# A change to a kernel

A Trainium2 kernel in raw Bass. Each change is traced through the code before it is run; then its result is given, and at the end why.

## The inputs

From the reference program:

~~~python
D_MODEL = 1024
BATCH = 1
SEQ = 256
DEPTH = 1
CTX_LEN = 256
GRID_W = 64
D_MIX = D_MODEL
RW_WIDTH = D_MIX // 2
RW_HEAD = 64
RW_HEADS = RW_WIDTH // RW_HEAD
DECAY_LORA = 64
AAA_LORA = 64
MLA_WIDTH = D_MIX - RW_WIDTH
MLA_HEADS = 8
QK_NOPE = 64
QK_ROPE = 32
QK_DIM = QK_NOPE + QK_ROPE
V_HEAD = MLA_WIDTH // MLA_HEADS
Q_LORA = 384
KV_LORA = 256
AXIS_DIM = QK_ROPE // 2
ROPE_THETA = 10000.0
Q_BLOCK = 128
NORM_EPS = 1e-6
LNX_EPS = 64e-5
ATTN_SCALE = QK_DIM ** -0.5
N_SHIFT = 3 * RW_WIDTH + 2 * DECAY_LORA + 2 * AAA_LORA
MLA_LAT = Q_LORA + KV_LORA + QK_ROPE
D_IN = N_SHIFT + RW_WIDTH + MLA_LAT + MLA_WIDTH
SPLITS = (N_SHIFT, N_SHIFT + RW_WIDTH, N_SHIFT + RW_WIDTH + MLA_LAT)
DEPTH_2 = 2
CHUNK = 64
SSM_WIDTH = D_MODEL // 4
SSM_GROUP = 16
SSM_GROUPS = SSM_WIDTH // SSM_GROUP
SSM_STATE = 64
GMLP_WIDTH = D_MODEL // 4
GMLP_HEADS = 4
GMLP_HEAD_DIM = GMLP_WIDTH // GMLP_HEADS
GMLP_WINDOW = 128
DIFF_WIDTH = D_MODEL // 2
DIFF_HEADS = 4
CONV_WIDTH = 3
def setup_inputs(seed=0):
    out = dict(first_inputs(seed))
    for name, value in second_inputs(seed + 1).items():
        if name != "x":
            out[name + "_2"] = value
    return out
def setup_inputs(seed=0):
    import zlib
    import numpy as np
    out = dict(_drawn_inputs(seed))
    spreads = {}
    factors = {'rw_w2': 8.0,
     'rw_a0': 7.277,
     'rw_kk': 5.737,
     'rw_ka': 6.059,
     'rw_lnx_g': 4.962,
     'rw_lnx_b': 8.0,
     'mla_q_norm_g': 8.0,
     'mla_kv_norm_g': 8.0,
     'mla_w_uq': 2.908,
     'ssm_a_re_2': 64.0,
     'ssm_a_im_2': 29.216,
     'ssm_log_dt_2': 29.504,
     'ssm_b_re_2': 40.856,
     'ssm_b_im_2': 43.128,
     'ssm_c_re_2': 40.608,
     'ssm_c_im_2': 41.2,
     'ssm_b_glu_2': 43.393,
     'gmlp_v_g_2': 5.746,
     'gmlp_b_s_2': 5.228,
     'q_norm_g_2': 4.509,
     'k_norm_g_2': 4.938,
     'subln_g_2': 4.937,
     'ffn_norm_g_2': 3.231,
     'conv_b_2': 3.173}
    for name, (base, spread) in spreads.items():
        noise = np.random.default_rng([zlib.crc32(name.encode()), seed]).standard_normal(out[name].shape)
        drawn = base * np.exp(spread * noise) if base else spread * noise
        out[name] = jnp.asarray(drawn.astype(out[name].dtype))
    for name, factor in factors.items():
        out[name] = (out[name] * factor).astype(out[name].dtype)
    return out
~~~

## The kernel

This version passes the check below. Parts that the changes do not touch are left out, as marked.

~~~python
from contextlib import ExitStack
from itertools import count as count_from
import math
import numpy as np
import concourse.bass as bass
from concourse import mybir
ALU = mybir.AluOpType
ACT = mybir.ActivationFunctionType
F32 = mybir.dt.float32
AX_X = mybir.AxisListType.X
MUL, ADD, SUB, MAX, POW = ALU.mult, ALU.add, ALU.subtract, ALU.max, ALU.pow
P = 128
D = 1024
SEQ = 256
KD = D // P
RW, HEAD, HEADS = 512, 64, 8
RB = RW // P
# ... lines 18 to 22 left out
EPS = 1e-6
DECAY = math.exp(-0.5)
DEPTH = 2
SSM, GROUPS, STATE = 256, 16, 64
ST = GROUPS * STATE // P
D_FF = 2816
FB = D_FF // P
PAIRS = 2
UP_TILES = FB // PAIRS
DOWN_K = 4
# ... lines 33 to 41 left out
COLS_1, COLS_2A, COLS_2B = {}, {}, {}
for table, rows in ((COLS_1, (("norm_g", 8), ("mu_prev", 14), ("mu_next", 14), ("w0", 8), ("a0", 8), ("kk", 4), ("ka", 4),
                              ("rk", 4), ("lnx_g", 4), ("lnx_b", 4), ("q_g", 3), ("kv_g", 2), ("ada_b", 24))),
                    (COLS_2A, (("conv01", 88), ("attn_g", 8), ("ffn_g", 8), ("ssm_d", 2), ("b_glu", 2), ("v_g", 2), ("sub_g", 1))),
                    (COLS_2B, (("conv2", 44), ("conv_b", 44), ("a_re", 8), ("a_im", 8)))):
    at = 0
    for name, n in rows:
        table[name] = at
        at += n
# ... lines 51 to 69 stand in the diff
    put("up_incl", (i[:, None] <= i[None, :]).astype(np.float32))
    put("lo_strict", (i[:, None] > i[None, :]).astype(np.float32))
    put("lo_incl", (i[:, None] >= i[None, :]).astype(np.float32))
    put("ident64", np.tile(np.eye(64), (2, 1)))
    put("quad_par", ((i[:, None] // 32) % 2 == np.arange(2)[None, :]).astype(np.float32))
    tok = np.arange(SEQ)
# ... lines 76 to 83 left out
    put("time", np.tile(np.arange(256, dtype=np.float32), (P, 1)))
# ... lines 85 to 95 left out
def weight_tiles(w):
    tiles = []
    def add(name, src, k, cols):
        s = src.rearrange("(k p) n -> p k n", p=P)
        half = (k + 1) // 2
# ... lines 101 to 115 left out
    for l in range(DEPTH):
# ... lines 117 to 120 left out
        for n in range(UP_TILES):
            parts = []
            for half in range(2):
                c0 = half * D_FF + n * PAIRS * P
# ... lines 125 to 131 left out
PROJ = [[("w", 0, 0, 128, 512), ("a", 0, 128, 128, 512), ("g", 0, 256, 128, 256), ("g", 1, 384, 128, 256)],
# ... lines 133 to 139 left out
SHIFTED = [(k, i) for tile in PROJ for k, i, *_ in tile if k in MU_BLOCK]
GATES = [(k, i) for tile in PROJ for k, i, *_ in tile if k in ("g", "gm")]
LATENTS = [(k, i) for tile in PROJ for k, i, *_ in tile if k in ("cq", "ckv", "kr")]
US = {key: n + 1 for n, key in enumerate(SHIFTED)}
# ... lines 144 to 150 stand in the diff
 sine ssq ssq_a ssq_f t64_diag t_inv tables u_theta us var_1 var_a var_f vec_step vg_n vg_rstd vg_var weights_used
 x1 x_again x_in xs xs_a y_cubic y_gelu y_half y_hat y_rstd y_tanh y_var z_f""".split()
def build(nc, w, consts, out):
    tiles = weight_tiles(w)
    index = {name: n for n, (name, _) in enumerate(tiles)}
# ... lines 156 to 164 left out
    with ExitStack() as ctx:
        def sb(name, shape, dt=F32):
            return ctx.enter_context(nc.sbuf_tensor(name, shape, dt))
        con = sb("con", [P, N_CONST])
        ring = sb("ring", [P, RING_1 * SLOT])
        xc = sb("xc", [P, 4, D])
        mixT = sb("mixT", [P, 8, SEQ])
        prm = sb("prm", [P, 104])
        prm2 = sb("prm2", [P, 432])
        small = sb("small", [P, 512])
        NW = 30600
        work = sb("work", [P, NW])
        def take_work(at, *shape):
            n = int(np.prod(shape))
            assert at + n <= NW, (at, n)
            v = work[:, at:at + n]
            if len(shape) > 1:
                names = "abcd"[:len(shape)]
                v = v.rearrange(f"p ({' '.join(names)}) -> p {' '.join(names)}", **{k: m for k, m in zip(names, shape)})
            return v
        def C(name, n=P, rows=P):
            return con[0:rows, CONST[name]:CONST[name] + n]
# ... lines 187 to 190 left out
        S = {n: ctx.enter_context(nc.semaphore(n)) for n in SEMAPHORES}
# ... lines 192 to 196 left out
        def turn(key, pool="short"):
            first, n = (0, 6) if pool == "short" else (6, 2)
            b, use = first + turns[pool] % n, turns[pool] // n
            turns[pool] += 1
            assert key not in place, key
            place[key] = (b, use + 1)
            return bank_free[b], use
        def bank_of(key):
            return bank[place[key][0]]
        def filling(key):
            return bank_full[place[key][0]], 1
        def when_full(key):
            return bank_full[place[key][0]], place[key][1]
        def emptying(key):
            return bank_free[place[key][0]], 1
        def when_empty(key):
            return bank_free[place[key][0]], place[key][1]
# ... lines 214 to 218 left out
        kk = take_work(1024, RB, 512)
# ... lines 220 to 231 left out
        mod_rows = take_work(A0, 2 * D)
        kT = take_work(A0, HEADS, 512)
        gm = take_work(A0 + 4096, RB, SEQ)
        B0 = A0 + 5120
        hT = take_work(B0, KD, 512)
        junk = take_work(B0, D)
        xs = take_work(B0 + 4096, 4, D)
        sqk = take_work(B0 + 4096, RB, 512)
        rn = take_work(28040, 512)
# ... lines 241 to 246 stand in the diff
        U0 = A0 + 11776
        vm = take_work(B0, 4, 512)
        qT = take_work(A0 + 7168, HEADS, SEQ)
# ... lines 250 to 255 left out
        gate_rows = take_work(28552, D)
# ... lines 257 to 326 left out
        def shift_dest(key):
            kind, i = key
# ... lines 329 to 341 left out
        def _(pe):
            mm, tr = nc.tensor.matmul, nc.tensor.transpose
            ident = C("ident")
            used, partly = [0], [0]
            def weights(name, *shape):
# ... lines 347 to 350 left out
                v = slot(n)[:, 0:int(np.prod(shape))]
                return v.rearrange("p (k n) -> p k n", k=shape[0])
            def weights_done(key=None, ins=None):
                if ins is not None:
# ... lines 355 to 401 stand in the diff
                b = bank_of(("hT", k))
# ... lines 403 to 410 stand in the diff
                for kind, i, off, rows, toks in blocks:
# ... lines 412 to 420 stand in the diff
            for c, (sq, blocks, t) in enumerate([(sq_q, 3, 0), (sq_q, 3, 1)] + [(sq_kv, 2, t) for t in range(4)]):
                for k in range(blocks):
                    ins = mm(b[:, c:c + 1], sq[:, k, P * t:P * t + P], C("ones", 1), start=(k == 0), stop=(k == blocks - 1))
# ... lines 424 to 436 left out
            modulation_rows(4)
            modulation_rows(5)
            pe.wait_ge(S["us"], US[("v", 3)])
            for t in range(4):
                pe.wait_ge(*turn(("vtok", t)))
                b = bank_of(("vtok", t))
# ... lines 443 to 449 stand in the diff
                    pe.wait_ge(*turn(("q", t, j)))
                    b = bank_of(("q", t, j))
                    for k in range(3):
                        ins = mm(b[:, 0:e - a], lat_q[:, k, P * t:P * t + P], wt[:, k, a:e], start=(k == 0), stop=(k == 2))
                    ins.then_inc(*filling(("q", t, j)))
            weights_done(("q", 1, 1))
            wt = weights("ukv", 2, 1024)
# ... lines 457 to 471 left out
            for k in range(RB):
                pe.wait_ge(*turn(("kk_x", k)))
                b = bank_of(("kk_x", k))
                mm(b[:, :], C("expand", 512, 8)[:, P * k:P * k + P], rn[0:8, :], start=True, stop=True).then_inc(*filling(("kk_x", k)))
# ... lines 476 to 787 left out
            def project_out(l, name, tag):
                for j in range(2):
                    wt = weights((name, j) if l is None else (name, l, j), KD, 512)
# ... lines 791 to 803 left out
            for l in range(DEPTH):
# ... lines 805 to 816 left out
                wt = weights(("in2", l, 0), KD, 512)
# ... lines 818 to 969 left out
                for n in range(UP_TILES):
                    wt = weights(("up", l, n), 2 * KD, 256)
# ... lines 972 to 986 left out
                for n in range(DOWN_TILES):
                    rows = min(DOWN_K, FB - n * DOWN_K)
                    wt = weights(("down", l, n), rows, 1024)
                    for q in range(rows):
                        k = DOWN_K * n + q
                        pe.wait_ge(S["act_T"], FB * l + k + 1)
# ... lines 993 to 1002 left out
        @block.scalar
        def _(act):
            A = nc.scalar
# ... lines 1006 to 1048 stand in the diff
            sq_done = 0
            for blocks in PROJ:
                for kind, i, off, rows_, toks in blocks:
                    key = (kind, i)
                    act.wait_ge(*when_full(key))
                    b = bank_of(key)
                    if kind in MU_BLOCK:
# ... lines 1056 to 1059 left out
                        src = b[:, 0:toks].rearrange("p (s n) -> p s n", s=segs)
                        A.activation(ubuf[:, shifted % 2, 0:segs, 1:SEQ + 1], src, ACT.Copy)
                        A.activation(shift_dest(key), b[:, 0:toks], ACT.Identity, scale=small[:, 72 + m:73 + m]).then_inc(*emptying(key))
# ... lines 1063 to 1066 left out
                    elif kind in ("g", "gm"):
                        if gated >= 2:
                            act.wait_ge(*when_empty(GATES[gated - 2]))
                        A.activation(gtmp[:, gated % 2, :], b[:, 0:SEQ], ACT.Tanh, scale=0.5).then_inc(S["g_tanh"], 1)
                        gated += 1
                    elif kind == "kr":
                        A.activation(krT[0:32, :], b[0:32, :], ACT.Copy).then_inc(*emptying(key))
# ... lines 1074 to 1077 left out
                    if kind == "v":
                        act.wait_ge(S["kkf"], i + 1)
                        A.activation(sqk[:, i, :], kk[:, i, :], ACT.Square).then_inc(S["kk_sq"], 1)
            for t in range(4):
                act.wait_ge(*when_full(("vtok", t)))
                b = bank_of(("vtok", t))
                A.activation(vtok[:, t, :], b[:, :], ACT.Copy).then_inc(*emptying(("vtok", t)))
            act.wait_ge(S["rstd_lat"], 1)
            for t in range(2):
                for j, (a, e) in enumerate(((0, 480), (480, 768))):
                    act.wait_ge(*when_full(("q", t, j)))
                    b = bank_of(("q", t, j))
                    A.activation(qtok[:, t, a:e], b[:, 0:e - a], ACT.Copy, scale=small[:, 126 + t:127 + t]).then_inc(*emptying(("q", t, j)))
            for t in range(4):
                for j in range(2):
                    act.wait_ge(*when_full(("kv", t, j)))
                    b = bank_of(("kv", t, j))
                    src = b[:, :].rearrange("p (h n) -> p h n", h=4)
                    r = small[:, 128 + t:129 + t]
                    A.activation(vm[:, t, SEQ * j:SEQ * j + SEQ].rearrange("p (h n) -> p h n", h=4), src[:, :, 64:128], ACT.Copy, scale=r)
                    A.activation(ktok[:, t, :].rearrange("p (h n) -> p h n", h=8)[:, 4 * j:4 * j + 4, 0:64], src[:, :, 0:64], ACT.Copy, scale=r).then_inc(*emptying(("kv", t, j)))
# ... lines 1099 to 1103 left out
            for i in range(N + 1):
                if i < N:
# ... lines 1106 to 1109 left out
                    A.activation(prob[:, q, :], b[:, :], ACT.Exp, bias=small[:, 167 + q:168 + q], scale=ATTN_SCALE,
                                       accum_out=small[:, 170 + q:171 + q]).then_inc(*emptying(("s", i)))
# ... lines 1112 to 1246 left out
            for l in range(DEPTH):
# ... lines 1248 to 1319 left out
                def score_weights(n):
# ... lines 1321 to 1325 left out
                    for a, h in enumerate(heads):
                        q = 8 * t + 4 * c + h
                        ins = A.activation(probs[t][:, h, c, :], b[:, keys * a:keys * a + keys], ACT.Exp,
                                           bias=small[:, 16 + q:17 + q], scale=0.125, accum_out=small[:, 32 + q:33 + q])
                    ins.then_inc(*emptying(("ds", l, n)))
                def take_weights(n):
# ... lines 1332 to 1334 left out
                    A.activation(wT2[:, n, :], b[:, :], ACT.Copy).then_inc(*emptying(key))
# ... lines 1336 to 1341 left out
                for j in range(2):
                    act.wait_ge(*when_full(("doT", l, j)))
                    b = bank_of(("doT", l, j))
                    A.activation(mixT[:, 4 + 2 * j:6 + 2 * j, :].rearrange("p a b -> p (a b)"), b[:, :], ACT.Copy, scale=small[:, 366:367]).then_inc(*emptying(("doT", l, j)))
# ... lines 1346 to 1350 left out
                def gelu_part(m):
                    act.wait_ge(S["gelu_in"], FB * l + m + 1)
                    A.activation(ge[:, m % 2, 1, :], ge[:, m % 2, 0, :], ACT.Tanh, scale=GELU_C).then_inc(S["gelu_tanh"], 1)
                for m in range(FB):
                    act.wait_ge(*when_full(("up", l, m)))
                    b = bank_of(("up", l, m))
                    if m >= 2:
                        act.wait_ge(S["act_T"], FB * l + m - 1)
                    A.activation(hp[:, m % 2, :, 2:SEQ + 2], b[:, :].rearrange("p (a n) -> p a n", a=2), ACT.Copy)
                    for half in range(2):
                        ins = A.activation(cv[:, m % 2, half, :], b[:, SEQ * half:SEQ * half + SEQ], ACT.Identity, scale=k2(l, "conv2", 1, FB * half + m),
                                           bias=k2(l, "conv_b", 1, FB * half + m))
# ... lines 1363 to 1367 left out
        def _(vec):
            V = nc.vector
            TS, TT, STT, TC = V.tensor_scalar, V.tensor_tensor, V.scalar_tensor_tensor, V.tensor_copy
            def per(v, n, count):
                return v.rearrange("p (c o) -> p c o", o=1).to_broadcast([P, count, n])
            def rep(v, count):
                return v.rearrange("p (o n) -> p o n", o=1).to_broadcast([P, count, v.shape[1]])
            vec.wait_ge(S["c_tanh"], 1)
# ... lines 1376 to 1397 stand in the diff
            vec.wait_ge(S["vec_step"], next(vec_steps))
            TS(small[:, 88:104], col("w0", 16), 0.5, None, MUL).then_inc(S["vec_step"], 1)
            vec.wait_ge(S["vec_step"], next(vec_steps))
# ... lines 1401 to 1411 stand in the diff
                TT(small[:, 32 + 8 * j:40 + 8 * j], b[:, j, 0:8], col("ada_b", 8), ADD).then_inc(S["vec_step"], 1)
                vec.wait_ge(S["vec_step"], next(vec_steps))
                ins = TT(small[:, 16 + 8 * j:24 + 8 * j], b[:, j, 8:16], col("ada_b", 8, 8), ADD)
            ins.then_inc(*emptying("mod"))
            vec.wait_ge(*when_empty("mod"))
            STT(out=small[:, 16:24], in0=small[:, 16:24], scalar=1.0, in1=col("norm_g", 8), op0=ADD, op1=MUL).then_inc(S["vec_step"], 1)
            vec.wait_ge(S["vec_step"], next(vec_steps))
            ins = STT(out=small[:, 24:32], in0=small[:, 24:32], scalar=1.0, in1=col("norm_g", 8), op0=ADD, op1=MUL)
# ... lines 1420 to 1431 stand in the diff
                    key = (kind, i)
                    if kind in MU_BLOCK:
                        m, segs = MU_BLOCK[kind] + i, toks // SEQ
                        vec.wait_ge(*when_empty(key))
                        dst = shift_dest(key)[:, 0:toks].rearrange("p (s n) -> p s n", s=segs)
                        u = ubuf[:, shifted % 2, 0:segs, :]
                        STT(out=dst, in0=u[:, :, 0:SEQ], scalar=col("mu_prev", 1, m), in1=dst, op0=MUL, op1=ADD).then_inc(S["vec_step"], 1)
                        vec.wait_ge(S["vec_step"], next(vec_steps))
                        STT(out=dst, in0=u[:, :, 2:SEQ + 2], scalar=col("mu_next", 1, m), in1=dst, op0=MUL, op1=ADD).then_inc(S["us"], 1)
                        shifted += 1
                        if kind == "k":
                            vec.wait_ge(S["us"], US[key])
                            TS(kk[:, i, :], kb[:, i, :], col("kk", 1, i), None, MUL).then_inc(S["kkf"], 1)
                    elif kind in ("g", "gm"):
                        vec.wait_ge(*when_full(key))
                        b = bank_of(key)
# ... lines 1448 to 1453 stand in the diff
            vec.wait_ge(S["vec_step"], next(vec_steps))
            TS(small[:, 122:126], b[:, 2:6], 1.0 / KV_LORA, EPS, MUL, ADD).then_inc(*emptying("lat_ssq"))
            def rotate(v, t):
                n = v.shape[1]
                v = v.rearrange("p h (a f n) -> p h a f n", a=2, f=2)
                cs, sn = (C(name, 32)[:, 16 * t:16 * t + 16].rearrange("p (o a n) -> p o a n", o=1, a=2).to_broadcast([P, n, 2, 8]) for name in ("cos_ax", "sin_ax"))
# ... lines 1460 to 1473 left out
            TC(krt, b[:, 0:128].rearrange("p (t n) -> p t n", t=4)).then_inc(*emptying("krt"))
            vec.wait_ge(*when_empty("krt"))
            for t in range(2):
                rotate(krt[:, t:t + 1, :], t).then_inc(S["vec_step"], 1)
                vec.wait_ge(S["vec_step"], next(vec_steps))
# ... lines 1479 to 1486 stand in the diff
            for t in range(4):
                TC(ktok[:, t, :].rearrange("p (h n) -> p h n", h=8)[:, :, 64:96], krt[:, t:t + 1, :].to_broadcast([P, 8, 32])).then_inc(S["k_tok"], 1)
            for t in range(2):
# ... lines 1490 to 1494 left out
            TC(rn[0:8, :], b[0:8, :]).then_inc(*emptying("rn_T"))
            for k in range(RB):
                vec.wait_ge(*when_full(("kk_x", k)))
                b = bank_of(("kk_x", k))
                TT(kk[:, k, :], kk[:, k, :], b[:, :], MUL).then_inc(*emptying(("kk_x", k)))
            for j in range(4):
                vec.wait_ge(*when_full(("qT", j)))
                b = bank_of(("qT", j))
                TC(qT[0:QK, 2 * j:2 * j + 2, :].rearrange("p a b -> p (a b)"), b[0:QK, :]).then_inc(*emptying(("qT", j)))
            for h in range(1, HEADS, 2):
                vec.wait_ge(*when_full(("kT", h)))
                b = bank_of(("kT", h))
                TC(kT[0:QK, h, :], b[0:QK, :]).then_inc(*emptying(("kT", h)))
            N = 2 * HEADS
            def take_o(k):
                vec.wait_ge(*when_full(("o", k)))
                b = bank_of(("o", k))
                STT(out=mixT[:, 4 + k, :], in0=b[:, 0:SEQ], scalar=0.5, in1=gm[:, k, :], op0=MUL, op1=MUL).then_inc(*emptying(("o", k)))
# ... lines 1513 to 1529 left out
            def masked(dst, key, mask):
                vec.wait_ge(*when_full(key))
                b = bank_of(key)
                TT(dst, b[:, :].rearrange("p (a b) -> p a b", a=4), rep(C(mask), 4), MUL).then_inc(*emptying(key))
# ... lines 1534 to 1538 left out
                    ins = V.tensor_tensor_scan(LL[:, k, :], C("ones"), thw[:, k, :], 0.0, MUL, ADD)
# ... lines 1540 to 1600 left out
            def turn_blocks(n):
                if n % 2:
# ... lines 1603 to 1606 left out
                    for q in range(4):
                        rows = slice(32 * q, 32 * q + 32)
                        ins = V.transpose(sq_c[rows, :].rearrange("p (t n) -> p n t", t=32)[:, first_instance(n):first_instance(n) + 8, :], nt_sb[rows, :, rows])
                    ins.then_inc(S["block_T"], 1)
            def invert(p):
# ... lines 1612 to 1624 left out
                for b in (2, 4, 8, 16):
# ... lines 1626 to 1628 left out
                    rows = b if b < 16 else 4
# ... lines 1630 to 1916 left out
            for l in range(DEPTH):
# ... lines 1918 to 2112 left out
                def gate_part(m):
                    vec.wait_ge(S["gelu_tanh"], FB * l + m + 1)
                    p = m % 2
                    STT(out=ge[:, p, 1, :], in0=ge[:, p, 1, :], scalar=1.0, in1=cv[:, p, 0, :], op0=ADD, op1=MUL).then_inc(S["vec_step"], 1)
                    vec.wait_ge(S["vec_step"], next(vec_steps))
                    STT(out=actT[:, m, :], in0=ge[:, p, 1, :], scalar=0.5, in1=cv[:, p, 1, :], op0=MUL, op1=MUL).then_inc(S["act_T"], 1)
# ... lines 2119 to 2143 left out
                    vec.wait_ge(*when_empty(("down", l, q)))
        @block.gpsimd
        def _(pool):
            G = nc.gpsimd
# ... lines 2148 to 2156 stand in the diff
            rsqrt(small[:, 126:132], small[:, 120:126]).then_inc(S["rstd_lat"], 1)
            pool.wait_ge(*when_empty("kk_len"))
            rsqrt(small[:, 256:288], small[:, 256:288]).then_inc(S["kk_rn"], 1)
            off_steps = count_from(1)
            for n in range(8):
# ... lines 2162 to 2164 left out
                if d == 0:
                    if n == 4:
                        pool.wait_ge(*when_empty(("corner", 0)))
                    for q in range(4):
                        rows = slice(32 * q, 32 * q + 32)
                        G.tensor_copy(sq_c[rows, :].rearrange("p (t n) -> p n t", t=32)[:, first_instance(n):first_instance(n) + 8, :], nt_sb[rows, :, rows]).then_inc(S["off_step"], 1)
                        pool.wait_ge(S["off_step"], next(off_steps))
                for half in range(2):
                    lo, hi = 64 * half + 32 * d, 64 * half + 32 * (1 - d)
                    G.tensor_copy(offs[p][lo:lo + 32, il, :, 0:32], nt_sb[lo:lo + 32, :, hi:hi + 32]).then_inc(S["off_step"], 1)
                    pool.wait_ge(S["off_step"], next(off_steps))
                lo, hi = 64 * d, 64 * (1 - d)
                G.tensor_copy(offs[p][lo:lo + 64, il, :, 32:96], nt_sb[lo:lo + 64, :, hi:hi + 64]).then_inc(S["off_made"], 1)
# ... lines 2178 to 2181 left out
            G.memset(small[:, 383:384], 0.0).then_inc(S["y_rstd"], 1)
            def raw_angles(l):
                pool.wait_ge(S["u_theta"], l + 1)
                G.tensor_tensor(ang, small[:, 448:456].rearrange("p (c o) -> p c o", o=1).to_broadcast([P, ST, SEQ]),
                                     C("time", SEQ).rearrange("p (o n) -> p o n", o=1).to_broadcast([P, ST, SEQ]), MUL).then_inc(S["angle_raw"], 1)
# ... lines 2187 to 2189 left out
            for l in range(DEPTH):
# ... lines 2191 to 2194 left out
                for s in range(ST):
# ... lines 2196 to 2199 left out
                    G.tensor_tensor(pr1[:, s % 2, :], g, csc[:, s, 0:2, :].rearrange("p a b -> p (a b)"), MUL).then_inc(S["rotated"], 1)
                    G.tensor_tensor(pr2[:, s % 2, :], g, csc[:, s, 1:3, :].rearrange("p a b -> p (a b)"), MUL).then_inc(S["rotated"], 1)
# ... lines 2202 to 2207 left out
                    rsqrt(small[:, 352 + 4 * t:356 + 4 * t], small[:, 344 + 4 * t:348 + 4 * t]).then_inc(S["d_rstd"], 1)
                pool.wait_ge(*when_empty(("out2", l, 1, 1)))
                pool.wait_ge(S["var_a"], 2 * l + 1)
                rsqrt(small[:, 258:260], small[:, 256:258]).then_inc(S["rstd_a"], 1)
# ... lines 2212 to 2217 stand in the diff
                    count[0] += 1
                def spread(src, rows, n):
                    return src.rearrange("(o n) -> o n", o=1).to_broadcast([rows, n])
                count = [0]
                for c, part in enumerate(("re", "im")):
# ... lines 2223 to 2233 left out
                for q, name in enumerate(("lambda_q1_2", "lambda_q2_2", "lambda_k1_2", "lambda_k2_2")):
                    go(lam_b[:, q, :], spread(w[name][l], P, 64))
                go(ldt_b, spread(w["ssm_log_dt_2"][l], P, 16))
# ... lines 2237 to 2242 stand in the diff
                    sp.wait_ge(*when_empty(("st", 4)))
                    sp.wait_ge(*when_empty(("st", 5)))
                    sp.dma_start(xc[:, 0:2, :], w["x"].rearrange("a (t p) d -> p (a t) d", p=P)).then_inc(S["x_again"], 16)
                if name in ("final_g", ("out", 0)):
                    sp.wait_ge(*when_empty(("st", 2)))
                    sp.wait_ge(*when_empty(("st", 3)))
                if name == ("out", 1):
                    sp.wait_ge(*when_empty(("corner", 1)))
                if replaces[n] is not None:
                    sem, value = released[replaces[n]]
                    sp.wait_ge(sem, value)
                elif slot_of[n] >= RING_1:
                    sp.wait_ge(*when_full(("y", 0)))
                if name[0] == "up" and name[2] == 3 and name[1] + 1 < DEPTH:
                    sp.wait_ge(S["rstd_a"], 2 * name[1] + 1)
                    load_params(name[1] + 1)
                for (a, e), shape, src in parts:
                    dst = slot(n)[:, a:e]
                    if shape:
                        dst = dst.rearrange("p (k n) -> p k n", k=shape[0])
                    sp.dma_start(dst, src).then_inc(slot_full[slot_of[n]], 16)
            for q in range(4):
                sp.wait_ge(*when_empty(("down", DEPTH - 1, q)))
            sp.dma_start(out.rearrange("a (t p) d -> p (a t) d", p=P), xc[:, 0:2, :]).then_inc(S["out_done"], 16)
            sp.wait_ge(S["out_done"], 16)
# ... lines 2268 to 2282 left out
~~~

## The check

Each version is built for the chip and then run in the instruction-level simulator with its race detector on. The run must end, and the outputs must be finite and agree with the reference within bounds. A version can fail by a data race, a semaphore race, a deadlock, NaN or inf, wrong values, a read of memory that it has not written, or a refusal by the build. The simulator fills memory that was never written with NaN and refuses most reads of bytes that still belong to an earlier tile.

## Change 1, to the kernel above

~~~diff
--- before.py
+++ after.py
@@ -51,19 +51,20 @@
     table["all"] = at
 CONST = {}
 at = 0
-for name, n in (("ident", 128), ("half_ones", 128), ("ones", 128), ("up_strict", 128), ("up_incl", 128), ("lo_strict", 128),
+for name, n in (("ident", 128), ("row_sel", 2), ("negpow", 1), ("half_ones", 128), ("ones", 128), ("up_strict", 128), ("up_incl", 128), ("lo_strict", 128),
                 ("lo_incl", 128), ("ident64", 64), ("quad_par", 2), ("cos_ax", 32), ("sin_ax", 32), ("cos_d", 64), ("sin_d", 64),
-                ("time", 256), ("group_par", 128), ("state_par", 2), ("head_sel", 32), ("expand", 512), ("window", 128),
-                ("negpow", 1)):
+                ("time", 256), ("group_par", 128), ("state_par", 2), ("head_sel", 32), ("expand", 512), ("window", 128)):
     CONST[name] = at
     at += n
 N_CONST = at
+N_FIRST = CONST["half_ones"]
 def shape_constants():
     c = np.zeros((P, N_CONST), np.float32)
     i = np.arange(P)
     def put(name, a):
         c[:a.shape[0], CONST[name]:CONST[name] + a.shape[1]] = a
     put("ident", np.eye(P))
+    put("row_sel", (i[:, None] % 32 == np.arange(2)[None, :]).astype(np.float32))
     put("half_ones", (i[:, None] // 64 == i[None, :] // 64).astype(np.float32))
     put("ones", np.ones((P, P)))
     put("up_strict", (i[:, None] < i[None, :]).astype(np.float32))
@@ -144,7 +145,7 @@
 ORDER = ((2, 3, 0, 1), (3, 2, 1, 0))
 SCORES = [(0, (0, 1, 2, 3))] * 2 + [(1, (0, 1))] * 2 + [(1, (2, 3))] * 2
 BLOCK = 32
-SEMAPHORES = """a_bar_sc act_T angle angle_raw b_spread bk_ch block_T bonus_in c0 c_masked c_silu c_tanh consts crow d_bias d_hat
+SEMAPHORES = """a_bar_sc act_T cc_zero first_consts hT_even hT_odd ssq_ctx angle angle_raw b_spread bk_ch block_T bonus_in c0 c_masked c_silu c_tanh consts crow d_bias d_hat
  d_rstd d_var d_w decays derived dt_exp e_made ends g_tanh gelu_in gelu_tanh h0 hp_pads k_tok kk_rn kk_sq kkf
  lam_exp lam_sum lora lw_in m_bias m_prob mix_gmlp mix_rw mix_ssm mod_cols off_made off_step out_done p2_load pads
  params_1 params_2 q_tok qk_rot qk_rstd qk_var rk_used rotated rotated_used rstd_1 rstd_a rstd_f rstd_lat scanned
@@ -241,6 +242,7 @@
         ubuf = take_work(B0 + 8192, 2, 2, 258)
         gtmp = take_work(B0 + 9224, 2, SEQ)
         crow, cth = take_work(B0 + 9736, P), take_work(B0 + 9864, P)
+        cc = take_work(B0 + 10632, KD, 32)
         prow = take_work(B0 + 9992, P)
         prow2 = take_work(B0 + 10120, 4, P)
         lora = take_work(29576, 2, 512)
@@ -355,47 +357,40 @@
                     ins.then_inc(S["weights_used"], 1)
                     partly[0] += 1
                 released.append((bank_full[place[key][0]], place[key][1]) if ins is None else (S["weights_used"], partly[0]))
-            pe.wait_ge(S["consts"], 16)
+            pe.wait_ge(S["first_consts"], 16)
             pe.wait_ge(S["c_silu"], 1)
             pe.wait_ge(*turn("ccol"))
             b = bank_of("ccol")
             tr(b[:, 0:16], crow[0:16, :], ident[0:16, 0:16]).then_inc(*filling("ccol"))
             pe.wait_ge(*when_empty("ccol"))
-            cc = small[:, 0:16].rearrange("p (j k) -> p k j", j=2)
             def modulation_rows(n):
                 wt = weights(("ada", n), KD, 512)
                 pe.wait_ge(*turn(("mod_row", n)))
                 b = bank_of(("mod_row", n))
-                for k in range(KD):
-                    ins = mm(b[0:2, :], cc[:, k, :], wt[:, k, :], start=(k == 0), stop=(k == KD - 1))
+                for half in range(2):
+                    for q in range(4):
+                        k = 2 * q + half
+                        ins = mm(b[32 * q:32 * q + 32, :], cc[:, k, :], wt[:, k, :], start=(half == 0), stop=(half == 1))
                 ins.then_inc(*filling(("mod_row", n)))
                 weights_done(("mod_row", n))
-            def modulation_columns(key, rows, ns):
-                for n in ns:
-                    pe.wait_ge(*when_empty(("mod_row", n)))
-                pe.wait_ge(*turn(key))
+            def modulation_columns(key, rows, n, ns):
+                pe.wait_ge(*when_empty(("mod_row", n)))
+                if n == ns[0]:
+                    pe.wait_ge(*turn(key, "long"))
                 b = bank_of(key)
-                for m in range(4 * len(ns)):
-                    ins = tr(b[:, 2 * m:2 * m + 2], rows[0:2, P * m:P * m + P], ident[0:2, 0:2])
-                ins.then_inc(*filling(key))
+                for m in range(4 * (n - ns[0]), 4 * (n - ns[0]) + 4):
+                    ins = mm(b[:, 2 * m:2 * m + 2], rows[:, P * m:P * m + P], C("row_sel", 2), start=True, stop=True)
+                if n == ns[-1]:
+                    ins.then_inc(*filling(key))
             modulation_rows(0)
             modulation_rows(1)
+            modulation_columns("mod", mod_rows, 0, range(4))
             pe.wait_ge(S["params_1"], 16 * 13)
             pe.wait_ge(*turn("prm"))
             b = bank_of("prm")
             tr(b[:, 0:COLS_1["all"]], prow[0:COLS_1["all"], :], ident[0:COLS_1["all"], 0:COLS_1["all"]]).then_inc(*filling("prm"))
-            pe.wait_ge(S["params_2"], 16 * 24)
-            pe.wait_ge(*turn("prm2"))
-            b = bank_of("prm2")
-            at = 0
-            for l in range(DEPTH):
-                for n, rows in enumerate((COLS_2A["all"], COLS_2B["all"])):
-                    ins = tr(b[:, at:at + rows], prow2[0:rows, 2 * l + n, :], ident[0:rows, 0:rows])
-                    at += rows
-            ins.then_inc(*filling("prm2"))
             modulation_rows(2)
-            modulation_rows(3)
-            modulation_columns("mod", mod_rows, range(4))
+            modulation_columns("mod", mod_rows, 1, range(4))
             pe.wait_ge(S["xs"], 4)
             for k in range(KD):
                 pe.wait_ge(*turn(("hT", k)))
@@ -403,8 +398,9 @@
                 for t in range(4):
                     ins = tr(b[:, P * t:P * t + P], xs[:, t, P * k:P * k + P], ident)
                 ins.then_inc(*filling(("hT", k)))
-            for k in range(KD):
-                pe.wait_ge(*when_empty(("hT", k)))
+            modulation_columns("mod", mod_rows, 2, range(4))
+            modulation_rows(3)
+            modulation_columns("mod", mod_rows, 3, range(4))
             for n, blocks in enumerate(PROJ):
                 width = blocks[-1][2] + blocks[-1][3]
                 wt = weights(("in", n), KD, width)
@@ -412,9 +408,22 @@
                     pe.wait_ge(*turn((kind, i)))
                     b = bank_of((kind, i))
                     for k in range(KD):
+                        if kind == "w":
+                            pe.wait_ge(S[("hT_even", "hT_odd")[k % 2]], k // 2 + 1)
                         ins = mm(b[0:rows, 0:toks], wt[:, k, off:off + rows], hT[:, k, 0:toks], start=(k == 0), stop=(k == KD - 1))
                     ins.then_inc(*filling((kind, i)))
                 weights_done((kind, i))
+                if n == 0:
+                    pe.wait_ge(S["params_2"], 16 * 24)
+                    pe.wait_ge(*turn("prm2"))
+                    b = bank_of("prm2")
+                    at = 0
+                    for l in range(DEPTH):
+                        for j, rows in enumerate((COLS_2A["all"], COLS_2B["all"])):
+                            ins = tr(b[:, at:at + rows], prow2[0:rows, 2 * l + j, :], ident[0:rows, 0:rows])
+                            at += rows
+                    ins.then_inc(*filling("prm2"))
+            pe.wait_ge(S["consts"], 16)
             pe.wait_ge(*when_empty(("kr", 0)))
             pe.wait_ge(*turn("lat_ssq"))
             b = bank_of("lat_ssq")
@@ -443,7 +452,8 @@
                 for k in range(RB):
                     ins = tr(b[:, P * k:P * k + P], vb[:, k, P * t:P * t + P], ident)
                 ins.then_inc(*filling(("vtok", t)))
-            modulation_columns("mod_gate", gate_rows, range(4, 6))
+            for n in range(4, 6):
+                modulation_columns("mod_gate", gate_rows, n, range(4, 6))
             wt = weights("uq", 3, 768)
             for t in range(2):
                 for j, (a, e) in enumerate(((0, 480), (480, 768))):
@@ -1006,43 +1016,34 @@
             for j, name in enumerate(("c", "c_ctx")):
                 src = w[name].rearrange("a (k p) -> (a k) p", p=P) if name == "c" else w[name].rearrange("(k p) -> k p", p=P)
                 act.dma_start(crow[8 * j:8 * j + 8, :], src).then_inc(S["crow"], 16)
-            act.dma_start(con[:, :], consts).then_inc(S["consts"], 16)
+            act.dma_start(con[:, 0:N_FIRST], consts[:, 0:N_FIRST]).then_inc(S["first_consts"], 16)
             for j, name in enumerate(("x", "ctx")):
                 act.dma_start(xc[:, 2 * j:2 * j + 2, :], w[name].rearrange("a (t p) d -> p (a t) d", p=P)).then_inc(S["x_in"], 16)
-            rows = {"norm_g": w["norm_g"][0], "mu_prev": w["shift_mu"][0, 0], "mu_next": w["shift_mu"][0, 1], "w0": w["rw_w0"][0].rearrange("d n -> (d n)"),
-                    "a0": w["rw_a0"][0].rearrange("d n -> (d n)"), "kk": w["rw_kk"][0], "ka": w["rw_ka"][0], "rk": w["rw_rk"][0].rearrange("h n -> (h n)"),
-                    "lnx_g": w["rw_lnx_g"][0], "lnx_b": w["rw_lnx_b"][0], "q_g": w["mla_q_norm_g"][0], "kv_g": w["mla_kv_norm_g"][0],
-                    "ada_b": w["ada_b"][0]}
-            for name, src in rows.items():
-                n = src.shape[0] // P
-                act.dma_start(prow[COLS_1[name]:COLS_1[name] + n, :], src.rearrange("(k p) -> k p", p=P)).then_inc(S["params_1"], 16)
-            for j, name in enumerate(("rw_w2", "rw_a2")):
-                act.dma_start(lora[:, j, :], w[name][0].rearrange("d e n -> (d e) n")).then_inc(S["lora"], 16)
-            for l in range(DEPTH):
-                a, b = prow2[:, 2 * l, :], prow2[:, 2 * l + 1, :]
-                flat = {"attn_g": "attn_norm_g_2", "ffn_g": "ffn_norm_g_2", "ssm_d": "ssm_d_2", "b_glu": "ssm_b_glu_2", "v_g": "gmlp_v_g_2", "sub_g": "subln_g_2"}
-                loads = [(a, COLS_2A["conv01"] + 44 * q, w["conv_w_2"][l, q].rearrange("(k p) -> k p", p=P)) for q in range(2)]
-                loads += [(a, COLS_2A[n], w[full_name][l].rearrange("(k p) -> k p", p=P)) for n, full_name in flat.items()]
-                loads += [(b, COLS_2B["conv2"], w["conv_w_2"][l, 2].rearrange("(k p) -> k p", p=P)),
-                          (b, COLS_2B["conv_b"], w["conv_b_2"][l].rearrange("(k p) -> k p", p=P)),
-                          (b, COLS_2B["a_re"], w["ssm_a_re_2"][l].rearrange("(t g) p -> t (g p)", g=2)),
-                          (b, COLS_2B["a_im"], w["ssm_a_im_2"][l].rearrange("(t g) p -> t (g p)", g=2))]
-                for tile, r, src in loads:
-                    act.dma_start(tile[r:r + src.shape[0], :], src).then_inc(S["params_2"], 16)
             act.wait_ge(S["crow"], 32)
             A.activation(cth[0:16, :], crow[0:16, :], ACT.Tanh, scale=0.5).then_inc(S["c_tanh"], 1)
+            def take_row(n):
+                act.wait_ge(*when_full(("mod_row", n)))
+                b = bank_of(("mod_row", n))
+                A.activation(mod_rows[:, 512 * n:512 * n + 512], b[:, :], ACT.Copy).then_inc(*emptying(("mod_row", n)))
+            take_row(0)
             act.wait_ge(S["x_in"], 32)
-            for t in range(4):
+            for t in range(2):
                 A.activation(junk, xc[:, t, :], ACT.Square, accum_out=small[:, 112 + t:113 + t]).then_inc(S["ssq"], 1)
                 act.wait_ge(S["ssq"], t + 1)
-            act.wait_ge(S["mod_cols"], 1)
+            for n in range(1, 3):
+                take_row(n)
             for k in range(0, KD, 2):
                 act.wait_ge(*when_full(("hT", k)))
                 b = bank_of(("hT", k))
+                A.activation(hT[:, k, :], b[:, :], ACT.Copy).then_inc(*emptying(("hT", k)))
+            take_row(3)
+            act.wait_ge(S["mod_cols"], 1)
+            for k in range(0, KD, 2):
+                act.wait_ge(*when_empty(("hT", k)))
                 for j in range(2):
-                    ins = A.activation(hT[:, k, SEQ * j:SEQ * j + SEQ], b[:, SEQ * j:SEQ * j + SEQ], ACT.Identity,
-                                       bias=small[:, 32 + 8 * j + k:33 + 8 * j + k], scale=small[:, 16 + 8 * j + k:17 + 8 * j + k])
-                ins.then_inc(*emptying(("hT", k)))
+                    h = hT[:, k, SEQ * j:SEQ * j + SEQ]
+                    ins = A.activation(h, h, ACT.Identity, bias=small[:, 32 + 8 * j + k:33 + 8 * j + k], scale=small[:, 16 + 8 * j + k:17 + 8 * j + k])
+                ins.then_inc(S["hT_even"], 1)
             act.wait_ge(S["pads"], 1)
             act.wait_ge(S["c0"], 1)
             shifted = gated = 0
@@ -1376,22 +1377,25 @@
             STT(out=crow[0:16, :], in0=cth[0:16, :], scalar=1.0, in1=crow[0:16, :], op0=ADD, op1=MUL).then_inc(S["c_silu"], 1)
             vec.wait_ge(*when_full("ccol"))
             b = bank_of("ccol")
-            TS(small[:, 0:16], b[:, 0:16], 0.5, None, MUL).then_inc(*emptying("ccol"))
+            vec.wait_ge(S["cc_zero"], 1)
+            TS(cc[:, :, 0:2], b[:, 0:16].rearrange("p (j k) -> p k j", j=2), 0.5, None, MUL).then_inc(*emptying("ccol"))
+            vec.wait_ge(S["x_in"], 32)
+            for t in range(2, 4):
+                STT(out=xs[:, t, :], in0=xc[:, t, :], scalar=1.0, in1=xc[:, t, :], op0=MUL, op1=MUL, accum_out=small[:, 112 + t:113 + t]).then_inc(S["ssq_ctx"], 1)
+            vec.wait_ge(S["ssq_ctx"], 2)
+            vec.wait_ge(S["ssq"], 2)
+            TS(small[:, 116:120], small[:, 112:116], 1.0 / D, EPS, MUL, ADD).then_inc(S["var_1"], 1)
             def take_row(n, dst):
                 vec.wait_ge(*when_full(("mod_row", n)))
                 b = bank_of(("mod_row", n))
-                TC(dst, b[0:2, :]).then_inc(*emptying(("mod_row", n)))
-            take_row(0, mod_rows[0:2, 0:512])
-            take_row(1, mod_rows[0:2, 512:1024])
+                TC(dst, b[:, :]).then_inc(*emptying(("mod_row", n)))
+            vec.wait_ge(S["rstd_1"], 1)
+            for t in range(4):
+                TS(xs[:, t, :], xc[:, t, :], small[:, 116 + t:117 + t], None, MUL).then_inc(S["xs"], 1)
             vec.wait_ge(*when_full("prm"))
             b = bank_of("prm")
             TC(prm[:, 0:COLS_1["all"]], b[:, 0:COLS_1["all"]]).then_inc(*emptying("prm"))
             vec.wait_ge(*when_empty("prm"))
-            vec.wait_ge(*when_full("prm2"))
-            b = bank_of("prm2")
-            TC(prm2[:, 0:430], b[:, 0:430]).then_inc(*emptying("prm2"))
-            vec.wait_ge(S["ssq"], 4)
-            TS(small[:, 116:120], small[:, 112:116], 1.0 / D, EPS, MUL, ADD).then_inc(S["var_1"], 1)
             TT(small[:, 72:86], col("mu_prev", 14), col("mu_next", 14), ADD).then_inc(S["vec_step"], 1)
             vec.wait_ge(S["vec_step"], next(vec_steps))
             TS(small[:, 72:86], small[:, 72:86], -1.0, 1.0, MUL, ADD).then_inc(S["vec_step"], 1)
@@ -1401,11 +1405,10 @@
             TS(small[:, 104:108], col("ka", 4), 0.5, None, MUL).then_inc(S["vec_step"], 1)
             vec.wait_ge(S["vec_step"], next(vec_steps))
             TS(small[:, 108:112], col("ka", 4), -0.5, 1.0, MUL, ADD).then_inc(S["c0"], 1)
-            vec.wait_ge(S["rstd_1"], 1)
-            for t in range(4):
-                TS(xs[:, t, :], xc[:, t, :], small[:, 116 + t:117 + t], None, MUL).then_inc(S["xs"], 1)
-            take_row(2, mod_rows[0:2, 1024:1536])
-            take_row(3, mod_rows[0:2, 1536:2048])
+            for k in range(1, KD, 2):
+                vec.wait_ge(*when_full(("hT", k)))
+                b = bank_of(("hT", k))
+                TC(hT[:, k, :], b[:, :]).then_inc(*emptying(("hT", k)))
             vec.wait_ge(*when_full("mod"))
             b = bank_of("mod")[:, 0:32].rearrange("p (m j) -> p j m", j=2)
             for j in range(2):
@@ -1420,12 +1423,11 @@
             ins.then_inc(S["mod_cols"], 1)
             vec.wait_ge(S["mod_cols"], 1)
             for k in range(1, KD, 2):
-                vec.wait_ge(*when_full(("hT", k)))
-                b = bank_of(("hT", k))
+                vec.wait_ge(*when_empty(("hT", k)))
                 for j in range(2):
-                    ins = TS(hT[:, k, SEQ * j:SEQ * j + SEQ], b[:, SEQ * j:SEQ * j + SEQ], small[:, 16 + 8 * j + k:17 + 8 * j + k],
-                             small[:, 32 + 8 * j + k:33 + 8 * j + k], MUL, ADD)
-                ins.then_inc(*emptying(("hT", k)))
+                    h = hT[:, k, SEQ * j:SEQ * j + SEQ]
+                    ins = TS(h, h, small[:, 16 + 8 * j + k:17 + 8 * j + k], small[:, 32 + 8 * j + k:33 + 8 * j + k], MUL, ADD)
+                ins.then_inc(S["hT_odd"], 1)
             shifted = gated = 0
             for blocks in PROJ:
                 for kind, i, off, rows_, toks in blocks:
@@ -1448,6 +1450,10 @@
                         gated += 1
                         vec.wait_ge(S["g_tanh"], gated)
                         STT(out=(grw if kind == "g" else gm)[:, i, :], in0=gtmp[:, (gated - 1) % 2, :], scalar=1.0, in1=b[:, 0:SEQ], op0=ADD, op1=MUL).then_inc(*emptying(key))
+                if blocks is PROJ[0]:
+                    vec.wait_ge(*when_full("prm2"))
+                    b = bank_of("prm2")
+                    TC(prm2[:, 0:430], b[:, 0:430]).then_inc(*emptying("prm2"))
             vec.wait_ge(*when_full("lat_ssq"))
             b = bank_of("lat_ssq")
             TS(small[:, 120:122], b[:, 0:2], 1.0 / Q_LORA, EPS, MUL, ADD).then_inc(S["vec_step"], 1)
@@ -1479,8 +1485,8 @@
             vec.wait_ge(*when_full("kk_len"))
             b = bank_of("kk_len")
             TS(small[:, 256:288], b[:, 0:32], 1e-24, None, MAX).then_inc(*emptying("kk_len"))
-            take_row(4, gate_rows[0:2, 0:512])
-            take_row(5, gate_rows[0:2, 512:1024])
+            take_row(4, gate_rows[:, 0:512])
+            take_row(5, gate_rows[:, 512:1024])
             vec.wait_ge(*when_full("mod_gate"))
             b = bank_of("mod_gate")[:, 0:16].rearrange("p (m j) -> p j m", j=2)
             TT(small[:, 64:72], b[:, 0, :], col("ada_b", 8, 16), ADD).then_inc(*emptying("mod_gate"))
@@ -2148,9 +2154,10 @@
             def rsqrt(out_, in_):
                 rows, n = in_.shape
                 return G.tensor_tensor(out_, in_, C("negpow", 1, rows).to_broadcast([rows, n]), POW)
+            G.memset(cc, 0.0).then_inc(S["cc_zero"], 1)
             G.memset(ubuf[:, :, :, 0], 0.0)
             G.memset(ubuf[:, :, :, SEQ + 1], 0.0).then_inc(S["pads"], 1)
-            pool.wait_ge(S["consts"], 16)
+            pool.wait_ge(S["first_consts"], 16)
             pool.wait_ge(S["var_1"], 1)
             rsqrt(small[:, 116:120], small[:, 116:120]).then_inc(S["rstd_1"], 1)
             pool.wait_ge(*when_empty("lat_ssq"))
@@ -2212,6 +2219,29 @@
                 G.memset(hp[:, :, :, 0:2], 0.0).then_inc(S["hp_pads"], 1)
         @block.sync
         def _(sp):
+            def load_first_vectors():
+                rows = {"norm_g": w["norm_g"][0], "mu_prev": w["shift_mu"][0, 0], "mu_next": w["shift_mu"][0, 1], "w0": w["rw_w0"][0].rearrange("d n -> (d n)"),
+                        "a0": w["rw_a0"][0].rearrange("d n -> (d n)"), "kk": w["rw_kk"][0], "ka": w["rw_ka"][0], "rk": w["rw_rk"][0].rearrange("h n -> (h n)"),
+                        "lnx_g": w["rw_lnx_g"][0], "lnx_b": w["rw_lnx_b"][0], "q_g": w["mla_q_norm_g"][0], "kv_g": w["mla_kv_norm_g"][0],
+                        "ada_b": w["ada_b"][0]}
+                for name, src in rows.items():
+                    n = src.shape[0] // P
+                    sp.dma_start(prow[COLS_1[name]:COLS_1[name] + n, :], src.rearrange("(k p) -> k p", p=P)).then_inc(S["params_1"], 16)
+            def load_later_vectors():
+                sp.dma_start(con[:, N_FIRST:N_CONST], consts[:, N_FIRST:N_CONST]).then_inc(S["consts"], 16)
+                for j, name in enumerate(("rw_w2", "rw_a2")):
+                    sp.dma_start(lora[:, j, :], w[name][0].rearrange("d e n -> (d e) n")).then_inc(S["lora"], 16)
+                for l in range(DEPTH):
+                    a, b = prow2[:, 2 * l, :], prow2[:, 2 * l + 1, :]
+                    flat = {"attn_g": "attn_norm_g_2", "ffn_g": "ffn_norm_g_2", "ssm_d": "ssm_d_2", "b_glu": "ssm_b_glu_2", "v_g": "gmlp_v_g_2", "sub_g": "subln_g_2"}
+                    loads = [(a, COLS_2A["conv01"] + 44 * q, w["conv_w_2"][l, q].rearrange("(k p) -> k p", p=P)) for q in range(2)]
+                    loads += [(a, COLS_2A[n], w[full_name][l].rearrange("(k p) -> k p", p=P)) for n, full_name in flat.items()]
+                    loads += [(b, COLS_2B["conv2"], w["conv_w_2"][l, 2].rearrange("(k p) -> k p", p=P)),
+                              (b, COLS_2B["conv_b"], w["conv_b_2"][l].rearrange("(k p) -> k p", p=P)),
+                              (b, COLS_2B["a_re"], w["ssm_a_re_2"][l].rearrange("(t g) p -> t (g p)", g=2)),
+                              (b, COLS_2B["a_im"], w["ssm_a_im_2"][l].rearrange("(t g) p -> t (g p)", g=2))]
+                    for tile, r, src in loads:
+                        sp.dma_start(tile[r:r + src.shape[0], :], src).then_inc(S["params_2"], 16)
             def load_params(l):
                 def go(dst, src):
                     sp.dma_start(dst, src).then_inc(S["p2_load"], 16)
@@ -2237,6 +2267,10 @@
                 go(wglu, w["ssm_w_glu_2"][l].rearrange("(k p) n -> p k n", p=P))
                 assert count[0] == P2_DMAS, count
             for n, (name, parts) in enumerate(tiles):
+                if name == ("ada", 3):
+                    load_first_vectors()
+                if name == ("in", 1):
+                    load_later_vectors()
                 if n == first_2:
                     sp.wait_ge(S["bk_ch"], 8)
                     load_params(0)
~~~

### Trace

1. Hunks in order.
- Constants: `row_sel` is added and `negpow` moves behind `ident`; `N_FIRST = CONST["half_ones"]`.
- Semaphores `cc_zero`, `first_consts`, `hT_even`, `hT_odd`, `ssq_ctx` are added.
- `cc` moves from `small[:, 0:16]` to `work` at B0+10632, 8×32 floats.
- PE: `modulation_rows` uses four 32-partition outputs; `modulation_columns` becomes a `row_sel` matmul in the long pool (banks 6, 7); the order of `mod_row`, `prm`, `hT`, `prm2` changes; the hT wait becomes two semaphores.
- ACT: vector loads go; `take_row` for rows 0..3; squares for t=0,1 only; hT is copied raw, then modulated in place.
- DVE: the `cc` write, squares for t=2,3, reordered scale and odd hT blocks, `prm2` after PROJ[0], full-height gate rows.
- Pool: memset of `cc`; wait on `first_consts`.
- SP: first vectors before `("ada", 3)`, later vectors and the rest of `con` before `("in", 1)`.

2. Constants. Offsets: ident 0..127, row_sel 128..129, negpow 130, half_ones 131, so N_FIRST = 131. The two DMAs cover [0,131) and [131,N_CONST), disjoint and complete. PE uses ident and row_sel after `first_consts` 16; Pool uses negpow after the same wait. PE first uses "ones" at lat_ssq, behind `pe.wait_ge(S["consts"], 16)`. DVE `rotate` reads cos_ax after `when_full("lat_ssq")`, hence after consts. Pool's later steps pass `when_empty("lat_ssq")`. The printed early ACT lines read no constant.

3. Is `cc` complete and ordered? Pool zeroes 256 columns and increments `cc_zero`; DVE waits for 1, then writes `cc[:, :, 0:2]` from ccol column 8j+k, viewed as p k j, matching the crow row 8j+k. PE waits `when_empty("ccol")`, which follows both writes. So columns 2..31 are zeros, not NaN.

4. Does the split modulation sum add up? half=0 writes k=0,2,4,6 at partitions 0,32,64,96 with start=True; half=1 adds k=1,3,5,7 with start=False. The Trainium skill's PSUM page says the flags clear bits per bank and 32-partition quadrant, so four groups in four quadrants do not disturb each other. Column tiles at 0/32/64/96 with 32 stationary columns are legal. All 128 rows are defined. `row_sel` is 1 where i%32==j, so row j, 32+j, 64+j, 96+j sum to token j: all eight k once. Output is [128,2] at column 2m, as the transpose gave.

5. Does repeated start in the "mod" bank lose data? n=0 writes columns 0..7, n=3 columns 24..31. Each is a single matmul, and start clears bits, never bytes. The only increment sits at n == 3. DVE reads 0:32 afterwards. For mod_gate n=4 gives m=0..3, n=5 gives m=4..7, covering 0:16.

6. Bank turns. Short: ccol 0, mod_row0 1, mod_row1 2, prm 3, mod_row2 4, hT0 5, hT1 0, hT2 1, hT3 2, hT4 3, hT5 4, hT6 5, hT7 0, mod_row3 1, w 2. Long: mod 6, mod_gate 7; two turns leave later long keys on their former banks with one more use, counted on both sides by `place`.

7. Can the new order deadlock? ACT: take 0, squares, take 1, take 2, hT0,2,4,6, take 3, mod_cols. DVE: ccol, squares, xs, prm, hT1,3,5,7, mod. PE: mr0, mr1, columns 0 (needs ACT take 0), prm, mr2, columns 1 (take 1), xs, hT. hT4 needs prm emptied, which DVE does before its hT loop; hT6 needs hT0 copied by ACT; hT7 needs hT1 copied by DVE; mr3 needs hT2 copied. ACT take 3 precedes `mod_cols`, and DVE reaches mod after its odd copies. x_in is issued by ACT before take 0. No cycle appears.

8. SP order: ada 0..2, first vectors, ada 3, in 0, later vectors, in 1. PE needs params_1 (13 loads, 13 names) before mr2; no wait of SP for ada 0..2 can require mr2, since ring slots free from the oldest tile. PE needs params_2 (2×12 = 24) after PROJ[0], which needs only in 0. The loads precede the slot wait of in 1. prm2's turn looks back six to hT7, already copied.

9. Squares. DVE writes `xs[:, 2:4]` as scratch and accumulates into small 114, 115; ACT fills 112, 113. DVE waits `ssq_ctx` 2 and `ssq` 2 before reading 112:116 and before rewriting xs. Both inputs are the same SBUF view, so no quadrant mismatch. Is `junk` a hazard? It covers hT blocks 0 and 1: block 0 is rewritten by ACT after its own ssq wait, block 1 by DVE after `ssq` 2. Closed.

10. hT in place. ACT copies k even with `emptying`, waits `when_empty` for that k, modulates both 256-column halves, and increments hT_even: 1..4. DVE does the same for odd k. PE waits for k=0 even 1, k=1 odd 1, k=7 odd 4. Scales and biases at small 16..47 are ready through `mod_cols`. Later projections follow "w" on PE. sqk overlays xs; ACT reaches it after mod_row3 was full, which PE issued after all hT transposes.

11. Removed ordering. ACT's printed reads of small 72+m wait for c0. DVE reads `col` after its `when_empty("prm")`. The prm2 copy gets its read ordering from much later waits. mod_rows now occupies 128 partitions in A0..A0+2047; kT overlays it only after "mod" is consumed. gate_rows, 28552..29575, ends at lora and starts after rn.

12. Does something overwrite `cc` (B0+10632..10887) before mod_rows 4 and 5, or prow2 (B0+10120..10631) before the prm2 transposes? The printed tiles hT, xs, ubuf, gtmp, crow, prow, gm, vm, qT, rn and lora do not reach either. The A0 value and the latent tiles are left out, so this rests on the printed lines.

13. Weighing: no fault is found. The riskiest new access is PE reading hT after in-place modulation, closed by `pe.wait_ge(S[("hT_even", "hT_odd")[k % 2]], k // 2 + 1)`; the remaining doubt is the placement of `cc` against tiles left out. The forecast is a pass.

Verdict before the run: it passes the check (chance of passing: 77 in 100).

### Result

The version passed the check. It also gave the right result on a Trainium2 chip.

## Why change 1 passed

A near version deadlocked:

~~~text
DeadlockException: Deadlock detected!
simulate(): machine quiescent with 54 timeline(s) still parked — deadlock:
  core 0 I-118: parked on SemWait { wait: SyncWait { sync_type: semaphore, id: 208, ant_name: Some("bank_free3"), wait_mode: sem_ge_imm, wait_value: Some(1), wait_reg: None }, receive_overhead_ns: 29 }
~~~

From that version to this one:

~~~diff
--- before.py
+++ after.py
@@ -377,5 +377,5 @@
                 pe.wait_ge(*when_empty(("mod_row", n)))
                 if n == ns[0]:
-                    pe.wait_ge(*turn(key))
+                    pe.wait_ge(*turn(key, "long"))
                 b = bank_of(key)
                 for m in range(4 * (n - ns[0]), 4 * (n - ns[0]) + 4):
@@ -1022,13 +1022,14 @@
             act.wait_ge(S["crow"], 32)
             A.activation(cth[0:16, :], crow[0:16, :], ACT.Tanh, scale=0.5).then_inc(S["c_tanh"], 1)
+            def take_row(n):
+                act.wait_ge(*when_full(("mod_row", n)))
+                b = bank_of(("mod_row", n))
+                A.activation(mod_rows[:, 512 * n:512 * n + 512], b[:, :], ACT.Copy).then_inc(*emptying(("mod_row", n)))
+            take_row(0)
             act.wait_ge(S["x_in"], 32)
             for t in range(2):
                 A.activation(junk, xc[:, t, :], ACT.Square, accum_out=small[:, 112 + t:113 + t]).then_inc(S["ssq"], 1)
                 act.wait_ge(S["ssq"], t + 1)
-            def take_row(n):
-                act.wait_ge(*when_full(("mod_row", n)))
-                b = bank_of(("mod_row", n))
-                A.activation(mod_rows[:, 512 * n:512 * n + 512], b[:, :], ACT.Copy).then_inc(*emptying(("mod_row", n)))
-            for n in range(3):
+            for n in range(1, 3):
                 take_row(n)
             for k in range(0, KD, 2):
~~~

The easiest place to break was the bank held by "mod". `modulation_columns("mod", mod_rows, 0, range(4))` takes the bank at n=0, but `ins.then_inc(*filling(key))` runs only at n == 3. Between them PE issues `prm`, `modulation_rows(2)`, all eight hT blocks and `modulation_rows(3)`. DVE empties "mod" only after that increment.

The line that keeps this right is `pe.wait_ge(*turn(key, "long"))`, which puts "mod" on bank 6, outside the six short banks. The short turns are then ccol 0, mod_row 0 and 1 on 1 and 2, prm 3, mod_row 2 on 4, hT0 5, and hT1 to hT7 on 0, 1, 2, 3, 4, 5, 0. Each reuse waits for a reader that can already run.

The near version had `pe.wait_ge(*turn(key))`. There "mod" took bank 3, prm 4, mod_row 2 bank 5, and hT0 to hT3 banks 0, 1, 2, 3. hT3 therefore waited for `bank_free3` at 1, exactly the message's semaphore and value. Only emptying "mod" gives that, and PE fills "mod" after hT. PE thus waits on its own later instruction. The message does not name the key of I-118, so hT3 is likely. The rule comes from `turn` in the code. The message confirms it.

The trace in hindsight. Steps 6 and 7 decided it: recounted, the short banks match, including "mod_row3 1, w 2", and the listed waits have no cycle. Step 7 leaves out hT5, which needs bank 4 emptied of mod_row 2; ACT does that before its hT copies. The trace put "mod" on 6 but did not say that a short bank would hang, and named the in-place hT read as the riskiest access. Step 8 on ring slots, step 11 on "much later waits" and step 12 on unprinted tiles rested on left-out lines. The pass shows that no fault appeared there in the simulator, and the chip run gave the right result.

To carry over. When a change takes a rotating PSUM bank early and fills it over several later steps, count the turns in between: if the rotation returns to that bank before its last fill, the issuing engine waits on itself.
